# FFN down-projection: staging of the weight tiles and the look-ahead schedule for operand preparation

A Trainium2 kernel in Tile, reviewed for correctness before it was run.

## The reference

~~~python
import math
import jax, jax.numpy as jnp
from jax import lax
import numpy as np
D_MODEL = 1024
BATCH = 1
SEQ = 1024
DEPTH = 2
N_EVEN = (DEPTH + 1) // 2
N_ODD = DEPTH // 2
QBLK = 128
EPS = 1e-6
MASK_VALUE = -1e30
A_WIDTH = D_MODEL // 2
A_HEAD_DIM = 64
A_HEADS = A_WIDTH // (2 * A_HEAD_DIM)
B_WIDTH = D_MODEL - A_WIDTH
POOL_WINDOWS = (2, 4, 8, 16)
B_GROUPS = len(POOL_WINDOWS)
B_GROUP_DIM = B_WIDTH // B_GROUPS
AB_IN = 3 * A_WIDTH + B_WIDTH
C_HEAD_DIM = 64
C_Q_HEADS = D_MODEL // C_HEAD_DIM
C_KV_HEADS = 2
C_GROUP = C_Q_HEADS // C_KV_HEADS
C_WINDOW = 128
C_IN = (C_Q_HEADS + 2 * C_KV_HEADS) * C_HEAD_DIM
D_FF = 2816
CONV_W = 3
kernel_name = "hybrid_diffattn_pool_swa_sink_convffn"
def rms_norm(x, g):
    xf = x.astype(jnp.float32)
    y = xf * lax.rsqrt(jnp.mean(xf * xf, axis=-1, keepdims=True) + EPS)
    return (y * g.astype(jnp.float32)).astype(x.dtype)
def alibi_slopes(n):
    return 2.0 ** (-8.0 * jnp.arange(1, n + 1, dtype=jnp.float32) / n)
def diff_attention(q, k, v, lam, lam_init, sub_g):
    B, S = q.shape[0], q.shape[1]
    nb = S // QBLK
    scale = A_HEAD_DIM ** -0.5
    slopes = alibi_slopes(A_HEADS)
    kf = k.astype(jnp.float32)
    vf = v.astype(jnp.float32)
    key_pos = jnp.arange(S)
    qb = q.reshape(B, nb, QBLK, A_HEADS, 2, A_HEAD_DIM).transpose(1, 0, 2, 3, 4, 5)
    def block(args):
        qi, i = args
        qpos = i * QBLK + jnp.arange(QBLK)
        rel = (qpos[:, None] - key_pos[None, :]).astype(jnp.float32)
        bias = jnp.where(rel[None] >= 0, -slopes[:, None, None] * rel[None], MASK_VALUE)
        s = jnp.einsum('bqhmd,bkhmd->bhmqk', qi.astype(jnp.float32), kf) * scale + bias[None, :, None]
        p = jax.nn.softmax(s, axis=-1)
        attn = p[:, :, 0] - lam * p[:, :, 1]
        return jnp.einsum('bhqk,bkhe->bqhe', attn, vf)
    o = lax.map(block, (qb, jnp.arange(nb)))
    o = o.transpose(1, 0, 2, 3, 4).reshape(B, S, A_HEADS, 2 * A_HEAD_DIM)
    o = rms_norm(o, sub_g) * (1.0 - lam_init)
    return o.reshape(B, S, A_WIDTH)
def pool_mixer(u, w_group, scale):
    B, S = u.shape[0], u.shape[1]
    uf = u.astype(jnp.float32)
    cs = jnp.pad(lax.cumsum(uf, axis=1), ((0, 0), (1, 0), (0, 0)))
    pos = jnp.arange(S)
    outs = []
    for g, w in enumerate(POOL_WINDOWS):
        lo_c, hi_c = g * B_GROUP_DIM, (g + 1) * B_GROUP_DIM
        csg = cs[:, :, lo_c:hi_c]
        start = jnp.maximum(pos + 1 - w, 0)
        win_sum = csg[:, 1:] - csg[:, start]
        cnt = jnp.minimum(pos + 1, w).astype(jnp.float32)
        outs.append(win_sum / cnt[None, :, None] - uf[:, :, lo_c:hi_c])
    pooled = jnp.stack(outs, axis=2)
    mixed = jnp.einsum('bsgc,gcd->bsgd', pooled, w_group.astype(jnp.float32))
    return mixed.reshape(B, S, B_WIDTH) * scale.astype(jnp.float32)
def sliding_window_attention(q, k, v, sinks):
    B, S = q.shape[0], q.shape[1]
    nb = S // QBLK
    scale = C_HEAD_DIM ** -0.5
    slopes = alibi_slopes(C_Q_HEADS).reshape(C_KV_HEADS, C_GROUP)
    sink = sinks.astype(jnp.float32).reshape(C_KV_HEADS, C_GROUP)[None, :, :, None, None]
    pad = ((0, 0), (QBLK, 0), (0, 0), (0, 0))
    kp = jnp.pad(k.astype(jnp.float32), pad)
    vp = jnp.pad(v.astype(jnp.float32), pad)
    qb = q.reshape(B, nb, QBLK, C_KV_HEADS, C_GROUP, C_HEAD_DIM).transpose(1, 0, 2, 3, 4, 5)
    a_idx = jnp.arange(QBLK)[:, None]
    j_idx = jnp.arange(2 * QBLK)[None, :]
    rel = QBLK + a_idx - j_idx
    alibi = -slopes[:, :, None, None] * rel.astype(jnp.float32)
    def block(args):
        qi, i = args
        kb = lax.dynamic_slice_in_dim(kp, i * QBLK, 2 * QBLK, axis=1)
        vb = lax.dynamic_slice_in_dim(vp, i * QBLK, 2 * QBLK, axis=1)
        key_pos = (i - 1) * QBLK + j_idx
        valid = (rel >= 0) & (rel < C_WINDOW) & (key_pos >= 0)
        bias = jnp.where(valid, alibi, MASK_VALUE)
        s = jnp.einsum('bqhgd,bkhd->bhgqk', qi.astype(jnp.float32), kb) * scale + bias
        m = jnp.maximum(jnp.max(s, axis=-1, keepdims=True), sink)
        p = jnp.exp(s - m)
        denom = jnp.sum(p, axis=-1, keepdims=True) + jnp.exp(sink - m)
        return jnp.einsum('bhgqk,bkhd->bqhgd', p / denom, vb)
    o = lax.map(block, (qb, jnp.arange(nb)))
    return o.transpose(1, 0, 2, 3, 4, 5).reshape(B, S, C_Q_HEADS * C_HEAD_DIM)
def diff_pool_layer(x, layer_idx, norm_g, w_in, q_g, k_g, lam_p, sub_g, w_group, pool_scale, w_out):
    B, S = x.shape[0], x.shape[1]
    proj = rms_norm(x, norm_g) @ w_in
    q, k, v, u = jnp.split(proj, [A_WIDTH, 2 * A_WIDTH, 3 * A_WIDTH], axis=-1)
    q = rms_norm(q.reshape(B, S, A_HEADS, 2, A_HEAD_DIM), q_g)
    k = rms_norm(k.reshape(B, S, A_HEADS, 2, A_HEAD_DIM), k_g)
    v = v.reshape(B, S, A_HEADS, 2 * A_HEAD_DIM)
    lam_init = 0.8 - 0.6 * math.exp(-0.3 * layer_idx)
    lp = lam_p.astype(jnp.float32)
    lam = jnp.exp(jnp.sum(lp[0] * lp[1])) - jnp.exp(jnp.sum(lp[2] * lp[3])) + lam_init
    a_out = diff_attention(q, k, v, lam, lam_init, sub_g)
    b_out = pool_mixer(u, w_group, pool_scale)
    mix = jnp.concatenate([a_out.astype(jnp.float32), b_out], axis=-1).astype(x.dtype)
    return x + mix @ w_out
def swa_layer(x, norm_g, w_in, q_g, k_g, sinks, w_out):
    B, S = x.shape[0], x.shape[1]
    proj = rms_norm(x, norm_g) @ w_in
    kv_w = C_KV_HEADS * C_HEAD_DIM
    q, k, v = jnp.split(proj, [C_Q_HEADS * C_HEAD_DIM, C_Q_HEADS * C_HEAD_DIM + kv_w], axis=-1)
    q = rms_norm(q.reshape(B, S, C_KV_HEADS, C_GROUP, C_HEAD_DIM), q_g)
    k = rms_norm(k.reshape(B, S, C_KV_HEADS, C_HEAD_DIM), k_g)
    v = v.reshape(B, S, C_KV_HEADS, C_HEAD_DIM)
    o = sliding_window_attention(q, k, v, sinks).astype(x.dtype)
    return x + o @ w_out
def conv_glu_ffn(x, norm_g, w_up, conv_w, conv_b, w_down):
    S = x.shape[1]
    h = rms_norm(x, norm_g) @ w_up
    hp = jnp.pad(h, ((0, 0), (CONV_W - 1, 0), (0, 0)))
    c = conv_b
    for j in range(CONV_W):
        c = c + conv_w[j] * hp[:, j:j + S]
    gate, up = jnp.split(c, 2, axis=-1)
    return x + (jax.nn.silu(gate) * up) @ w_down
def setup_inputs(seed: int = 0) -> dict:
    key = jax.random.key(seed)
    ks = jax.random.split(key, 24)
    f32 = jnp.float32
    nrm = lambda k, shape, s: jax.random.normal(k, shape, f32) * s
    return {
        "x": nrm(ks[0], (BATCH, SEQ, D_MODEL), 1.0),
        "ab_norm": 1.0 + nrm(ks[1], (N_EVEN, D_MODEL), 0.02),
        "ab_w_in": nrm(ks[2], (N_EVEN, D_MODEL, AB_IN), D_MODEL ** -0.5),
        "a_q_norm": 1.0 + nrm(ks[3], (N_EVEN, A_HEAD_DIM), 0.02),
        "a_k_norm": 1.0 + nrm(ks[4], (N_EVEN, A_HEAD_DIM), 0.02),
        "a_lambda": nrm(ks[5], (N_EVEN, 4, A_HEAD_DIM), 0.1),
        "a_sub_norm": 1.0 + nrm(ks[6], (N_EVEN, 2 * A_HEAD_DIM), 0.02),
        "b_w_group": nrm(ks[7], (N_EVEN, B_GROUPS, B_GROUP_DIM, B_GROUP_DIM), B_GROUP_DIM ** -0.5),
        "b_scale": 1.0 + nrm(ks[8], (N_EVEN, B_WIDTH), 0.1),
        "ab_w_out": nrm(ks[9], (N_EVEN, A_WIDTH + B_WIDTH, D_MODEL), (A_WIDTH + B_WIDTH) ** -0.5),
        "c_norm": 1.0 + nrm(ks[10], (N_ODD, D_MODEL), 0.02),
        "c_w_in": nrm(ks[11], (N_ODD, D_MODEL, C_IN), D_MODEL ** -0.5),
        "c_q_norm": 1.0 + nrm(ks[12], (N_ODD, C_HEAD_DIM), 0.02),
        "c_k_norm": 1.0 + nrm(ks[13], (N_ODD, C_HEAD_DIM), 0.02),
        "c_sinks": nrm(ks[14], (N_ODD, C_Q_HEADS), 0.5),
        "c_w_out": nrm(ks[15], (N_ODD, C_Q_HEADS * C_HEAD_DIM, D_MODEL), (C_Q_HEADS * C_HEAD_DIM) ** -0.5),
        "f_norm": 1.0 + nrm(ks[16], (DEPTH, D_MODEL), 0.02),
        "f_w_up": nrm(ks[17], (DEPTH, D_MODEL, 2 * D_FF), D_MODEL ** -0.5),
        "f_conv": nrm(ks[18], (DEPTH, CONV_W, 2 * D_FF), CONV_W ** -0.5),
        "f_conv_b": nrm(ks[19], (DEPTH, 2 * D_FF), 0.02),
        "f_w_down": nrm(ks[20], (DEPTH, D_FF, D_MODEL), D_FF ** -0.5),
    }
def reference(x, ab_norm, ab_w_in, a_q_norm, a_k_norm, a_lambda, a_sub_norm, b_w_group, b_scale,
              ab_w_out, c_norm, c_w_in, c_q_norm, c_k_norm, c_sinks, c_w_out,
              f_norm, f_w_up, f_conv, f_conv_b, f_w_down):
    for layer in range(DEPTH):
        if layer % 2 == 0:
            e = layer // 2
            x = diff_pool_layer(x, layer, ab_norm[e], ab_w_in[e], a_q_norm[e], a_k_norm[e],
                                a_lambda[e], a_sub_norm[e], b_w_group[e], b_scale[e], ab_w_out[e])
        else:
            o = layer // 2
            x = swa_layer(x, c_norm[o], c_w_in[o], c_q_norm[o], c_k_norm[o], c_sinks[o], c_w_out[o])
        x = conv_glu_ffn(x, f_norm[layer], f_w_up[layer], f_conv[layer], f_conv_b[layer], f_w_down[layer])
    return x
_drawn_inputs = setup_inputs
def setup_inputs(seed=0):
    import zlib
    import numpy as np
    out = dict(_drawn_inputs(seed))
    spreads = {}
    factors = {'a_q_norm': 5.07,
     'a_k_norm': 6.421,
     'a_sub_norm': 5.006,
     'c_norm': 8.0,
     'c_q_norm': 8.0,
     'c_k_norm': 8.0,
     'f_norm': 3.395,
     'f_conv_b': 3.419,
     'c_sinks': 64.0}
    for name, (base, spread) in spreads.items():
        noise = np.random.default_rng([zlib.crc32(name.encode()), seed]).standard_normal(out[name].shape)
        drawn = base * np.exp(spread * noise) if base else spread * noise
        out[name] = __import__('jax').numpy.asarray(drawn.astype(out[name].dtype))
    for name, factor in factors.items():
        out[name] = (out[name] * factor).astype(out[name].dtype)
    return out
~~~

## The kernel before

This version passed the check below.

Parts that the change does not touch are left out, as marked.

~~~python
import math
from contextlib import ExitStack
from itertools import islice
import numpy as np
import concourse.bacc as _bacc
import concourse.bass as bass
import concourse.tile as tile
from concourse import mybir
from concourse.bass_utils import run_bass_kernel_spmd as _run
from concourse._compat import with_exitstack
F32 = mybir.dt.float32
F32R = mybir.dt.float32r
I32 = mybir.dt.int32
AF = mybir.ActivationFunctionType
ALU = mybir.AluOpType
AX = mybir.AxisListType
P = 128
D = 1024
S = 1024
ND = D // P
NB = S // P
HALF = 512
NF = 22
EPS = 1e-6
BIG = 1e30
AH = 4
LAM_INIT = 0.8 - 0.6 * math.exp(-0.3 * 0)
WINDOWS = (2, 4, 8, 16)
NG = 4
RATES_A = (0.75, 0.75, 0.7, 1.5)
RATES_C = (0.6, 0.6, 0.6, 1.5)
SPLIT_A = 20
SPLIT_C = 2
RATE_OUT = 1.3
TAIL0 = 1
SLOT = 2 * P + 1
PRE_C = 6
PRE_G = (0, 0, 1, 0)
O_DVE = 0
CLAIM2 = 1
CLAIM = 1
TAIL1 = 6
UPB = 'qd'
CH = 1
X0 = 2
SQ = 2
W0 = 1
W1 = 1
ACC_DVE = ()
LO_IN = 0
LO_UP = 0
LO_OUT = 0
EARLY = 4
AHEAD = 3
FETCH = 9
PAR_NORM = 0
PAR_AQ, PAR_AK, PAR_SUB, PAR_CQ, PAR_CK = 32, 33, 34, 35, 36
PAR_BS = 37
PAR_SINK = 41
PAR_N = 57
class Trunk:
    def __init__(self, ctx, tc, I, out):
        self.tc, self.nc, self.I, self.out = tc, tc.nc, I, out
        mk = lambda name, bufs, **k: ctx.enter_context(tc.tile_pool(name=name, bufs=bufs, **k))
        self.pc = mk("const", 1)
        self.pt = mk("small", 4)
        self.pa = mk("acts", 1)
        self.ps = mk("psum", 1, space=bass.MemoryType.PSUM)
        self.pd = mk("spill", 1, space=bass.MemoryType.DRAM)
        self.n = 0
        self.scope = None
        ctx.callback(self.leave)
    BUFS = {"x": 8, "xg": 16, "rbc": 1, "wr": 2, "ws": 8}
    MIX_A = {"t": 5, "g": 9}
    MIX_C = {"t": 4, "g": 10}
    UP = {"snap": 4, "T": 12}
    DOWN = {"b": 11, "r": 3}
    def enter(self, bufs):
        self.leave()
        self.n += 1
        self.scope = self.tc.tile_pool(name=f"scope_{self.n}", bufs=1, reuse_waits="tile")
        self.pr, self.bufs = self.scope.__enter__(), bufs
    def leave(self):
        if self.scope is not None:
            self.scope.__exit__(None, None, None)
            self.scope = None
    def big(self, tag, dt=F32, shape=(P, 1024)):
        self.n += 1
        pool, bufs = (self.pa, self.BUFS) if tag in self.BUFS else (self.pr, self.bufs)
        return pool.tile(list(shape), dt, name=f"{tag}_{self.n}", tag=tag, bufs=bufs[tag])
    def half(self, dt=F32, shape=(P, 512)):
        self.n += 1
        return self.pa.tile(list(shape), dt, name=f"hf_{self.n}", tag="hf", bufs=4)
    def small(self, cols, tag, dt=F32, bufs=2):
        self.n += 1
        return self.pt.tile([P, cols], dt, name=f"{tag}_{self.n}", tag=tag, bufs=bufs)
    BANKS = {"s": 3, "q": 3, "d": 2}
    def bank(self, tag="q"):
        self.n += 1
        return self.ps.tile([P, 512], F32, name=f"ps{tag}_{self.n}", tag="ps" + tag, bufs=self.BANKS[tag])
    def mm3(self, out, pairs):
        k = 0
        n = 3 * len(pairs)
        for (ah, al), (bh, bl) in pairs:
            for a, b in ((ah, bh), (ah, bl), (al, bh)):
                self.nc.tensor.matmul(out, a, b, start=(k == 0), stop=(k == n - 1))
                k += 1
    def urgent(self, offset=4000):
        return self.tc.high_priority(offset=offset)
    def split(self, raw, hi, lo, eng=None):
        nc = self.nc
        nc.scalar.activation(hi, raw, AF.Copy)
        (eng or nc.vector).tensor_tensor(out=lo, in0=raw, in1=hi.bitcast(F32), op=ALU.subtract)
    def weave(self, main, side, rate):
        credit = 0.0
        for cost in main:
            credit += cost * rate
            while credit > 0:
                step = next(side, None)
                if step is None:
                    break
                credit -= step
    @staticmethod
    def drain(gen):
        for _ in gen:
            pass
    def load_split(self, src, tag="ws", shape=(P, 1024), eng=None, stage="wr"):
        nc = self.nc
        raw = self.big(stage, F32, shape)
        nc.sync.dma_start(raw[:], src)
        hi = self.big(tag, F32R, shape)
        lo = self.big(tag, F32R, shape)
        with self.urgent():
            self.split(raw[:], hi[:], lo[:], eng or nc.gpsimd)
        return hi, lo
    def rsqrt(self, out, z, cols, eng=None):
        nc = self.nc
        eng = eng or nc.vector
        tag = "v" if eng is nc.vector else "p"
        seed = self.small(cols, "seed" + tag, I32, bufs=1)
        nc.vector.tensor_scalar(seed[:], z.bitcast(I32), -0.5, float(0x5F3759DF), ALU.mult, ALU.add)
        nc.vector.tensor_scalar(z, z, -0.5, None, ALU.mult)
        y = seed[:].bitcast(F32)
        for it in range(3):
            t = self.small(cols, "nt" + tag, bufs=1)
            eng.tensor_tensor(out=t[:], in0=y, in1=y, op=ALU.mult)
            eng.tensor_tensor(out=t[:], in0=t[:], in1=z, op=ALU.mult)
            dst = self.small(cols, "ny" + tag)[:] if it < 2 else out
            if eng is nc.vector:
                eng.scalar_tensor_tensor(out=dst, in0=t[:], scalar=1.5, in1=y, op0=ALU.add, op1=ALU.mult)
            else:
                eng.tensor_scalar(t[:], t[:], 1.5, None, ALU.add)
                eng.tensor_tensor(out=dst, in0=t[:], in1=y, op=ALU.mult)
            y = dst
    def setup(self):
        nc, I = self.nc, self.I
        c = lambda name, cols, dt=F32: self.pc.tile([P, cols], dt, name=name, tag=name)
        self.cnt = c("cnt", 16)
        nc.sync.dma_start(self.cnt[:], I["counts"])
        nc.vector.reciprocal(self.cnt[:], self.cnt[:])
        self.gq = c("gq", 2)
        nc.vector.tensor_scalar(self.gq[:, 0:1], self.par[:, PAR_AQ:PAR_AQ + 1], -0.125, None, ALU.mult)
        nc.vector.tensor_scalar(self.gq[:, 1:2], self.par[:, PAR_CQ:PAR_CQ + 1], -0.125, None, ALU.mult)
        self.subg = c("subg", 1)
        nc.vector.tensor_scalar(
            self.subg[:], self.par[:, PAR_SUB:PAR_SUB + 1], 1.0 - LAM_INIT, None, ALU.mult)
        self.nsink = c("nsink", 16)
        nc.vector.tensor_scalar(
            self.nsink[:], self.par[:, PAR_SINK:PAR_SINK + 16], -1.0, None, ALU.mult)
    def setup_lambda(self):
        nc, I = self.nc, self.I
        c = lambda name, cols: self.pc.tile([P, cols], F32, name=name, tag=name)
        lam = self.half()
        nc.sync.dma_start(lam[:, :256], I["lam"])
        lp = lam[:, :256].rearrange("p (a b d) -> p a b d", a=2, b=2)
        pv = lam[:, 256:384].rearrange("p (a d) -> p a d", a=2)
        nc.vector.tensor_tensor(out=pv, in0=lp[:, :, 0, :], in1=lp[:, :, 1, :], op=ALU.mult)
        ls = c("lamsum", 2)
        nc.vector.tensor_reduce(ls[:], pv, axis=AX.X, op=ALU.add)
        le = c("lamexp", 2)
        nc.scalar.activation(le[:], ls[:], AF.Exp)
        self.neglam = c("neglam", 1)
        nc.vector.scalar_tensor_tensor(
            out=self.neglam[:], in0=le[:, 1:2], scalar=LAM_INIT, in1=le[:, 0:1],
            op0=ALU.subtract, op1=ALU.subtract)
    def norm_begin(self, idx, rbc=True):
        self.nidx = idx
        self.nxg = [(self.big("xg", F32R), self.big("xg", F32R)) for _ in range(ND)]
        self.nacc = [None, None]
        self.nr = self.small(NB, "r", bufs=2)
        self.nrbc = self.big("rbc") if rbc else None
    def norm_feed(self, d, h, x):
        nc = self.nc
        sl = slice(h * HALF, (h + 1) * HALF)
        g = self.par[:, PAR_NORM + 8 * self.nidx + d:PAR_NORM + 8 * self.nidx + d + 1]
        hi, lo = self.nxg[d]
        nc.scalar.activation(hi[:, sl], x, AF.Copy, scale=g)
        nc.vector.scalar_tensor_tensor(
            out=lo[:, sl], in0=x, scalar=g, in1=hi[:, sl].bitcast(F32), op0=ALU.mult, op1=ALU.subtract)
        sq = self.half()
        nc.scalar.activation(sq[:], x, AF.Square)
        if d == 0:
            self.nacc[h] = sq
        else:
            acc = self.nacc[h]
# ... lines 206 to 229 left out
    def contract(self, ws, gs, x, after=None, banks="dq", halves=(0, 1)):
# ... lines 231 to 234 left out
        for n, (d, h) in enumerate(order):
                yield 0.65 * len(ws)
                po = self.bank(banks[n % len(banks)])
                self.mm3(po[:], [((wh[:, d * P:(d + 1) * P], wl[:, d * P:(d + 1) * P]), g(h))
                                 for (wh, wl), g in zip(ws, gs)])
                xs = x[d][:, h * HALF:(h + 1) * HALF]
                with self.urgent():
                    nc.vector.tensor_tensor(out=xs, in0=po[:], in1=xs, op=ALU.add)
                if after is not None:
# ... lines 244 to 255 left out
    def scaled_feed(self, x):
        nc = self.nc
        def after(d, h, xs):
            with self.urgent(8000):
                if d is not None:
                    nc.scalar.dma_start(self.nspill[d * P:(d + 1) * P, h * HALF:(h + 1) * HALF], xs)
# ... lines 262 to 278 left out
    def ffn_up(self, layer, x, gd):
# ... lines 280 to 282 left out
        conv = self.pc.tile([P, 8 * NF], F32, name=f"conv_{self.n}", tag="conv", bufs=1)
        nc.sync.dma_start(conv[:], I["conv"][layer])
        HL = (P, 2, HALF)
        def load(i, tags=("wr", "x")):
            raws = [self.big(tag) for tag in tags]
            for k, raw in enumerate(raws):
                nc.sync.dma_start(raw[:], I["w_up"][layer, 2 * i + k])
            return raws
        def operand(raw):
            op = self.big("ws", F32R, HL)
            self.split2(raw, op)
            return op
        def product(bank, pairs, start=True, open=False):
            n, k = 3 * 4 * len(pairs), 0
            for op, bs in pairs:
                for d in range(4):
# ... lines 299 to 315 left out
            nc.scalar.activation(c[:], c[:], AF.Silu)
            return c
        def finish(cg, cu, i):
            nc.vector.tensor_tensor(out=cu[:], in0=cg[:], in1=cu[:], op=ALU.mult)
            nc.sync.dma_start(gd[i * P:(i + 1) * P, :], cu[:])
        B = [[[xg[4 * kh + d][h] for d in range(4)] for h in range(2)] for kh in range(2)]
        h0, h1 = slice(0, HALF), slice(HALF, S)
        ops, hrs = {}, {}
        raws = {0: load(0, ("wr", "wr")), 1: load(1, ("T", "T"))}
        def weights(i):
            ops[i] = [[operand(raws[i][k][:, sl]) for sl in (h0, h1)] for k in range(2)]
        def plain(i, h, k, bank, tag):
            po = self.bank(bank)
            product(po, [(ops[i][k][kh], B[kh][h]) for kh in range(2)])
            if h == 0:
                hrs[i, k] = self.big(tag)
            sl = slice(h * HALF, (h + 1) * HALF)
            nc.scalar.activation(hrs[i, k][:, sl], po[:], AF.Copy)
        with self.urgent():
            weights(0)
        plain(0, 0, 0, "s", "T")
        with self.urgent():
            weights(1)
        plain(0, 0, 1, "s", "T")
        plain(1, 0, 0, "s", "T")
        plain(1, 0, 1, "q", "T")
        raws[2] = load(2, ("wr", "wr"))
        plain(0, 1, 0, "s", "T")
        plain(0, 1, 1, "q", "T")
        weights(2)
        plain(1, 1, 0, "s", "T")
        plain(1, 1, 1, "q", "T")
        T1, T2, T3, T4 = [], [], [], []
        sub = lambda out, a, b: nc.vector.tensor_tensor(out=out, in0=a, in1=b, op=ALU.subtract)
        for d in range(4):
            x11, x12, x21, x22 = x[d][:, h0], x[d][:, h1], x[d + 4][:, h0], x[d + 4][:, h1]
            sub(x11, x12, x11)
            sub(x12, x22, x12)
            sub(x22, x22, x11)
            sub(x21, x21, x22)
        for i in range(2):
            finish(gate(hrs[i, 0], i, "T"), convolve(hrs[i, 1], 2 * i + 1, "T"), i)
        for d in range(4):
            x11, x12, x22 = x[d][:, h0], x[d][:, h1], x[d + 4][:, h1]
            for dst, src, tag in ((T1, x11, "T"), (T2, x22, "T"), (T3, x12, "T")):
                t = self.big(tag, F32R, HL)
                self.split2(src, t)
                dst.append(t)
        for h, k, bank in ((0, 0, "s"), (1, 0, "q"), (0, 1, "s"), (1, 1, "q")):
            plain(2, h, k, bank, "x")
        for d in range(4):
            t = self.big("xg", F32R, HL)
            self.split2(x[d + 4][:, h0], t)
            T4.append(t)
        finish(gate(hrs[2, 0], 2, "x"), convolve(hrs[2, 1], 5, "x"), 2)
        first = 3
        RIGHT = {1: B[0][0], 2: B[1][0], 3: B[1][1], 4: T4, 5: T1, 6: T2, 7: T3}
        seq = [(1, first), (2, first)]
        for i in range(first, NF):
            seq += [(6, i), (5, i), (7, i)]
            seq += [(1, i + 1)] if i + 1 < NF else []
            seq += [(4, i)]
            seq += [(2, i + 1)] if i + 1 < NF else []
            seq += [(3, i)]
        st = {}
        def total(a, b, op):
            t = self.half()
            nc.vector.tensor_tensor(out=t[:], in0=a, in1=b, op=op)
            return t
        def prepare(p, i):
            s = st.setdefault(i, {})
            rg, ru = raws[i]
            if p == 1:
                src = rg[:, h0]
            elif p == 2:
                src = rg[:, h1]
            elif p == 6:
                s["S1"] = total(ru[:, h0], ru[:, h1], ALU.add)
                s["S2"] = total(s["S1"][:], rg[:, h0], ALU.subtract)
                src = s["S2"][:]
            elif p == 5:
                src = s["S1"][:]
            elif p == 7:
                src = total(rg[:, h0], ru[:, h0], ALU.subtract)[:]
            elif p == 4:
                src = ru[:, h1]
            else:
                src = total(rg[:, h1], s["S2"][:], ALU.subtract)[:]
            s[p] = operand(src)
        def snap(bank):
            t = self.big("snap", F32, (P, HALF))
            nc.scalar.activation(t[:], bank[:], AF.Copy)
            return t
        def add(out, a, bank):
            nc.vector.tensor_tensor(out=out, in0=a[:], in1=bank[:], op=ALU.add)
        def step(p, i):
            s = st[i]
            run = lambda bank, start, open: product(bank, [(s[p], RIGHT[p])], start, open)
            if p == 1:
                s["X"] = self.bank("s")
                run(s["X"], True, True)
                with self.urgent():
                    s["u1"] = snap(s["X"])
            elif p == 6:
                run(s["X"], False, True)
                with self.urgent():
                    s["u2"] = snap(s["X"])
            elif p == 7:
                run(s["X"], False, True)
                with self.urgent():
                    u3 = snap(s["X"])
                    s["up"] = self.big("x")
                    add(s["up"][:, h1], u3, s["Y"])
            elif p == 4:
                run(s["X"], False, True)
                with self.urgent():
                    nc.scalar.activation(s["up"][:, h0], s["X"][:], AF.Copy)
                s["cu"] = convolve(s["up"], 2 * i + 1, "x")
            elif p == 2:
                z = self.bank("d")
                run(z, True, False)
                with self.urgent():
                    s["gt"] = self.big("x")
                    add(s["gt"][:, h0], s["u1"], z)
            elif p == 5:
                s["Y"] = self.bank("q")
                run(s["Y"], True, True)
            else:
                run(s["Y"], False, True)
                with self.urgent():
                    add(s["gt"][:, h1], s["u2"], s["Y"])
                finish(gate(s["gt"], i, "x"), s["cu"], i)
        raws[first], raws[first + 1] = load(first), load(first + 1)
        ahead = 7
        for n in range(ahead):
            prepare(*seq[n])
        for n, (p, i) in enumerate(seq):
            step(p, i)
            if n + ahead < len(seq):
                prepare(*seq[n + ahead])
            if p == 6 and i + 2 < NF:
                raws[i + 2] = load(i + 2)
    def ffn_down(self, layer, xs, gd, after, begin=lambda part: None):
        nc, I = self.nc, self.I
        w = I["w_down"][layer]
        K = NF // 2
        lo, hi = slice(0, HALF), slice(HALF, S)
        HL = (P, 2, HALF)
        seq = [(p, k) for p in (1, 5, 6, 3, 7, 2, 4) for k in range(K)]
        pairs = {1: (0, lo), 6: (0, lo), 3: (K, lo), 2: (K, lo), 4: (K, hi)}
        raws, ops = {}, {}
        stages = {p: ("r", "wr", "r", "wr", "r") for p in (5, 6, 3, 7, 2)}
        stages[1], stages[4] = ("wr", "wr", "r", "r", "r"), ("r",)
        taken = dict.fromkeys(stages, 0)
        def stage(p):
            t = self.big(stages[p][taken[p] % len(stages[p])], F32, HL)
            taken[p] += 1
            return t
        def fetch(p, k):
            if p in pairs:
                if k % 2 == 0:
                    t, n = stage(p), min(2, K - k)
                    off, cols = pairs[p]
                    nc.sync.dma_start(
                        t[:, :n, :], w[off + k:off + k + n, :, cols].rearrange("i p c -> p i c"))
                    raws[p, k], raws[p, k + 1] = t[:, 0, :], t[:, 1, :]
                return
            t = stage(p)
            first, second = ((k, hi), (K + k, hi)) if p == 5 else ((k, lo), (k, hi))
            for n, (row, cols) in enumerate((first, second)):
                nc.sync.dma_start(t[:, n, :], w[row, :, cols])
            raws[p, k] = t[:, 0, :], t[:, 1, :]
        g = lambda i, cols: gd[i * P:(i + 1) * P, cols]
        b1 = [self.half() for _ in range(EARLY)]
        for k in range(EARLY):
            nc.gpsimd.dma_start(b1[k][:], g(k, hi))
        bb = [self.big("b") for _ in range(K)]
        cc = [self.big("xg") for _ in range(K)]
        b11, b21 = [t[:, lo] for t in bb], [t[:, hi] for t in bb]
        b12, b22 = [t[:, lo] for t in cc], [t[:, hi] for t in cc]
        held = [self.big("xg") for _ in range(5)] + [self.big("rbc")]
        sums = [held[k // 2][:, (k % 2) * HALF:(k % 2 + 1) * HALF] for k in range(K)]
        x = [self.big("x") for _ in range(ND)]
        for k in range(EARLY, K):
            nc.gpsimd.dma_start(b11[k], g(k, hi))
        for k in range(K):
            if k < EARLY:
                nc.gpsimd.dma_start(b11[k], g(k, hi))
            nc.gpsimd.dma_start(b12[k], g(k, lo))
        for d in range(ND):
            nc.gpsimd.dma_start(x[d][:], xs[d * P:(d + 1) * P, :])
        for k in range(K):
            nc.gpsimd.dma_start(b22[k], g(K + k, lo))
        for k in range(K):
            nc.gpsimd.dma_start(b21[k], g(K + k, hi))
        def combine(out, a, b, op=ALU.subtract):
            nc.vector.tensor_tensor(out=out, in0=a, in1=b, op=op)
            return out
        def operand(src):
            op = self.big("ws", F32R, HL)
            self.split2(src, op)
            return op
        def prepare(p, k):
            r = raws.pop((p, k))
            with self.urgent(9000):
                if p == 1:
                    l, m = r, b1[k][:] if k < EARLY else b11[k]
                elif p == 5:
                    l = combine(sums[k], r[0], r[1], ALU.add)
                    m = combine(b11[k], b12[k], b11[k])
                elif p == 6:
                    l = combine(sums[k], sums[k], r)
                    m = combine(b11[k], b22[k], b11[k])
                elif p == 3:
                    l, m = combine(sums[k], r, sums[k]), b22[k]
                elif p == 7:
                    l = combine(r[0], r[0], r[1])
                    m = combine(b22[k], b22[k], b12[k])
                elif p == 2:
                    l, m = r, b21[k]
                else:
                    l, m = r, combine(b21[k], b21[k], b11[k])
                ops[p, k] = operand(l), operand(m)
        banks = {}
        def multiply(p, k, m):
            a, b = ops[p, k]
            opens, closes = p in (1, 5, 2) and k == 0, p in (3, 2, 4) and k == K - 1
            ah, al = (a[:, t, m * P:(m + 1) * P] for t in range(2))
            for n, (l, r) in enumerate(((ah, b[:, 0, :]), (ah, b[:, 1, :]), (al, b[:, 0, :]))):
                nc.tensor.matmul(banks[p][m][:], l, r, start=opens and n == 0, stop=closes and n == 2,
                                 skip_group_check=p != 2)
        def product(p):
            if p in (1, 5, 2):
                banks[p] = [self.bank(t) for t in ("ssqd" if p == 1 else "sqqd")]
            else:
                banks[p] = banks[5] if p == 3 else banks[1]
            n0 = seq.index((p, 0))
            last = K - 2 if p == 4 else K
            for k in range(last):
                for m in range(4):
                    multiply(p, k, m)
                lead(n0 + k)
            for m in range(4):
                for k in range(last, K):
                    multiply(p, k, m)
            d0 = 4 if p in (5, 7, 4) else 0
            cols = hi if p in (1, 2, 4) else lo
            for m in range(4):
                xm = x[d0 + m][:, cols]
                with self.urgent(12000):
                    nc.vector.tensor_tensor(out=xm, in0=banks[p][m][:], in1=xm, op=ALU.add)
        def done(d0, h):
            for d in range(d0, d0 + 4):
                after(d, h, x[d][:, h * HALF:(h + 1) * HALF])
        def lead(n):
            if n + FETCH < len(seq):
                fetch(*seq[n + FETCH])
            if n + AHEAD < len(seq):
                prepare(*seq[n + AHEAD])
        for n in range(FETCH):
            fetch(*seq[n])
        for n in range(AHEAD):
            prepare(*seq[n])
        for p in (1, 5, 6, 3):
            product(p)
        begin(0)
        done(0, 0)
        product(7)
        done(4, 0)
        after(None, 0, None)
        product(2)
        begin(1)
        done(0, 1)
        def rest():
            product(4)
            done(4, 1)
            after(None, 1, None)
            return
            yield
        return rest()
    def in_weights(self, src, eng=None):
        return [self.load_split(src[k], shape=(P, 4, 256), eng=eng) for k in range(2)]
    def in_tokens(self, w, xg, b, bank):
        po = self.bank(bank)
        out = po[:, 0:256]
        n = 0
        for d in range(ND):
            wh, wl = w[d // 4]
            xh, xl = (t[:, b * P:(b + 1) * P] for t in xg[d])
            for a, m in ((xh, wh), (xh, wl), (xl, wh)):
                self.nc.tensor.matmul(out, a, m[:, d % 4, :], start=(n == 0), stop=(n == 23))
                n += 1
        return out, po[:, 256:]
    def head_stats(self, po, sq, ms, raw):
        nc = self.nc
        with self.urgent():
            nc.scalar.activation(raw, po, AF.Copy)
            nc.scalar.activation(sq, po, AF.Square)
            nc.vector.tensor_reduce(
                ms, sq.rearrange("p (g e) -> p g e", e=64), axis=AX.X, op=ALU.add)
    def head_norm(self, ms, r, k, raws, blocks):
        nc = self.nc
        cols = NB * k
        msv = ms[:].rearrange("p (b k) -> p b k", k=k)
        rb = r[:, :, None].to_broadcast([P, NB, k])
        z = self.small(cols, "hz", bufs=1)
        zv = z[:].rearrange("p (b k) -> p b k", k=k)
        eng = nc.gpsimd
        eng.tensor_tensor(out=zv, in0=msv, in1=rb, op=ALU.mult)
        eng.tensor_tensor(out=zv, in0=zv, in1=rb, op=ALU.mult)
        eng.tensor_scalar(z[:], z[:], 1.0 / 64, EPS, ALU.mult, ALU.add)
        R = self.small(cols, "hr", bufs=1)
        self.rsqrt(R[:], z[:], cols, eng)
        Rv = R[:].rearrange("p (b k) -> p b k", k=k)
        eng.tensor_tensor(out=Rv, in0=Rv, in1=rb, op=ALU.mult)
        for i, raw in enumerate(raws):
            v = raw[:].rearrange("p (b k e) -> p b k e", b=blocks, k=k)
            nc.vector.tensor_tensor(
                out=v, in0=v,
                in1=Rv[:, i * blocks:(i + 1) * blocks, :, None].to_broadcast([P, blocks, k, 64]),
                op=ALU.mult)
    def stack_q(self, get, gain, dsts):
        nc = self.nc
        for h in range(2):
            pt = self.bank()
            for b in range(4):
                nc.tensor.transpose(pt[:, b * P:(b + 1) * P], get(4 * h + b), self.idn[:])
            sl = slice(h * HALF, (h + 1) * HALF)
            for m, dst in enumerate(dsts):
                rows, other = slice(m * 64, (m + 1) * 64), slice((1 - m) * 64, (2 - m) * 64)
                nc.scalar.activation(dst[rows, sl], pt[rows, :], AF.Copy, scale=gain[rows, :])
                nc.vector.scalar_tensor_tensor(
                    out=dst[other, sl], in0=pt[rows, :], scalar=gain[rows, :], in1=dst[rows, sl].bitcast(F32),
                    op0=ALU.mult, op1=ALU.subtract)
    def stack_k(self, get, gain, his, los):
        nc = self.nc
        for h in range(2):
            pt = self.bank()
            for b in range(4):
                nc.tensor.transpose(pt[:, b * P:(b + 1) * P], get(4 * h + b), self.idn[:])
            sl = slice(h * HALF, (h + 1) * HALF)
            for m, hi in enumerate(his):
                rows, other = slice(m * 64, (m + 1) * 64), slice((1 - m) * 64, (2 - m) * 64)
                nc.scalar.activation(hi[rows, sl], pt[rows, :], AF.Copy, scale=gain[rows, :])
                nc.scalar.activation(hi[other, sl], pt[rows, :], AF.Copy, scale=gain[rows, :])
                lo = los[m % len(los)]
                nc.vector.scalar_tensor_tensor(
                    out=lo[rows, sl], in0=pt[rows, :], scalar=gain[rows, :], in1=hi[rows, sl].bitcast(F32),
                    op0=ALU.mult, op1=ALU.subtract)
                if len(los) > 1:
                    nc.scalar.activation(lo[other, sl], lo[rows, sl].bitcast(F32), AF.Copy)
    def scores(self, out, m, q, k, qs, ks):
        nc = self.nc
        his, los = k
        lo = los[m % len(los)]
        rows = slice(0, P) if len(los) > 1 else slice(m * 64, (m + 1) * 64)
        nc.tensor.matmul(out, q[:, qs], his[m][:, ks], start=True, stop=False)
        nc.tensor.matmul(out, q[rows, qs], lo[rows, ks], start=False, stop=True)
    def project_qk(self, w, norm, raws, bank="d", tag="x"):
        xg, r, _ = norm
        raws += [self.big(tag), self.big("x")]
        if CLAIM:
            for raw in raws:
                self.claim(raw)
        ms = self.small(NB * 4, "hms", bufs=2)
        for b in range(NB):
            po, sq = self.in_tokens(w, xg, b, bank)
            self.head_stats(po, sq, ms[:, 4 * b:4 * b + 4],
                            raws[b // 4][:, (b % 4) * 256:(b % 4 + 1) * 256])
            if b == NB - 1:
                self.head_norm(ms, r, 4, raws, 4)
            yield 2.6
    def project_v(self, w, norm, raws, tag="x", bank="d"):
        xg, r, _ = norm
        raws += [self.big(tag), self.big("x")]
        for b in range(NB):
            po, _ = self.in_tokens(w, xg, b, bank)
            with self.urgent():
                self.nc.scalar.activation(
                    raws[b // 4][:, (b % 4) * 256:(b % 4 + 1) * 256], po, AF.Copy, scale=r[:, b:b + 1])
            yield 2.6
    def split_v(self, raws, h):
        vs = []
        for i in range(2):
            v = self.big("g", F32R, (P, 4, 2, P))
            src = raws[i][:].rearrange("p (b h e) -> p b h e", b=4, h=2)[:, :, h, :]
            self.split(src, v[:, :, 0, :], v[:, :, 1, :])
            vs.append(v)
        return vs
    def a_attend(self, h, raws, vs, o, before, tails):
        nc, I = self.nc, self.I
        tab = self.big("t")
        nc.sync.dma_start(tab[:], I["tab_a"][h])
        q = [self.big("g", F32R) for _ in range(2)]
        k = ([self.big("g", F32R) for _ in range(2)], [self.big("g", F32R) for _ in range(2)])
        get = lambda o: (lambda b: raws[b // 4][:, (b % 4) * 256 + o:(b % 4) * 256 + o + P])
        self.stack_q(get(0), self.gq[:, 0:1], q)
        self.stack_k(get(P), self.par[:, PAR_AK:PAR_AK + 1], *k)
        yield 8.0
        ms = self.small(NB, "oms")
        ls = self.small(2 * NB, "ls")
        for j in range(NB):
            n = (j + 1) * P
            if j == TAIL0:
                before()
            if j == TAIL1 - CH:
                self.a_norm(o, ms, ls, 0, nc.gpsimd)
            if j == TAIL1:
                self.a_turn(o, 0)
                yield 1.0
            l = ls[:, 2 * j:2 * j + 2]
            ps = []
# ... lines 728 to 782 left out
    def a_norm(self, o, ms, ls, c, eng):
# ... lines 784 to 790 left out
        R = self.small(4, "oR")
# ... lines 792 to 868 left out
    def claim(self, t):
        self.nc.gpsimd.memset(t[:, 0:1] if len(t.shape) == 2 else t[:, 0, 0:1], 0.0)
    def split_half(self, m, pair, h):
        sl = slice(h * HALF, (h + 1) * HALF)
# ... lines 873 to 890 left out
    def layer_a(self, w, norm, bd, after):
        I = self.I
# ... lines 893 to 927 left out
        def project_out():
# ... lines 929 to 931 left out
            for ks in ((4, 5, 6, 7), (0, 1)):
                ws, ms = [], []
                for k in ks:
                    ws.append(self.load_split(I["a_out"][k]))
                    if k < 4:
                        ms.append(am[k])
                        continue
                    raw = self.big("wr")
                    nc.sync.dma_start(raw[:], bd[(k - 4) * P:(k - 3) * P, :])
                    ms.append(self.split_mix(raw, "xg"))
# ... lines 942 to 970 left out
    def c_project_kv(self, w, norm, bank="s"):
# ... lines 972 to 987 left out
        return k, (vh, vl)
    def c_stack(self, raws, tag):
        q = [self.big(tag, F32R) for _ in range(4)]
        for t in range(2):
            get = lambda b: raws[b // 4][:, (b % 4) * 256 + t * P:(b % 4) * 256 + (t + 1) * P]
            self.stack_q(get, self.gq[:, 1:2], (q[t], q[2 + t]))
        return q
# ... lines 995 to 1057 left out
    def layer_c(self, w0, norm, rest, xd, after):
        I = self.I
# ... lines 1060 to 1118 left out
    def feed(self, spill=None):
        def after(d, h, xs):
            with self.urgent(8000):
                if d is None:
                    self.norm_stats(h)
# ... lines 1124 to 1129 left out
    def run(self):
        I = self.I
        xd = [self.pd.tile([D, S], F32, name=f"xd{i}", tag=f"xd{i}") for i in range(3)]
        gd = [self.pd.tile([NF * P, S], F32, name=f"gd{i}", tag=f"gd{i}") for i in range(2)]
# ... lines 1134 to 1137 left out
        self.par = self.pc.tile([P, PAR_N], F32, name="par", tag="par")
# ... lines 1139 to 1141 left out
        for i in range(4):
            self.load_half(I["xT"], x, 0, 2 * i, 2 * i + 2)
            w.append(self.load_split(I["a_u"][i], eng=self.nc.vector, stage="wr" if i < 2 else "t"))
        self.idn = self.pc.tile([P, P], F32, name="idn", tag="idn")
        self.nc.sync.dma_start(self.idn[:], I["ident"])
# ... lines 1147 to 1154 left out
        bd = self.pd.tile([512, S], F32, name="bd", tag="bd")
# ... lines 1156 to 1183 left out
def _constants():
# ... lines 1185 to 1198 left out
    counts = np.tile(np.arange(1, 17, dtype=np.float32)[None], (P, 1))
    return tab_a, tab_c.reshape(NG, P, 1024), counts, np.eye(P, dtype=np.float32)
def kernel(x, ab_norm, ab_w_in, a_q_norm, a_k_norm, a_lambda, a_sub_norm, b_w_group, b_scale,
           ab_w_out, c_norm, c_w_in, c_q_norm, c_k_norm, c_sinks, c_w_out,
           f_norm, f_w_up, f_conv, f_conv_b, f_w_down):
    A = lambda a: np.asarray(a)
    C = np.ascontiguousarray
# ... lines 1206 to 1247 left out
    for i, (k, v) in enumerate(ins.items()):
        aps[k] = nc.dram_tensor(f"in_{i}_dram", v.shape, mybir.dt.from_np(v.dtype), kind="ExternalInput").ap()
    out = nc.dram_tensor("out_0_dram", (D, S), F32, kind="ExternalOutput").ap()
    with tile.TileContext(nc, schedule_with_timeline_sim=True) as tc:
        trunk_kernel(tc, aps, out)
    nc.finalize()
# ... lines 1254 to 1256 left out
~~~

## The change

The change deepens the software pipeline of `ffn_down`. Weight fetches now run 14 steps ahead instead of 9. The old `prepare` is divided into `gather`, which forms the vector sums and differences 8 steps ahead, and a higher-priority `prepare`, which splits them into high and low parts 3 steps ahead. The first product stages its weights in two "wr" and four "x" tiles instead of reusing the three "r" tiles, so all six of its paired loads can be in flight at once and the matmuls start without waiting for slots.

~~~diff
--- before.py
+++ after.py
@@ -51,9 +51,10 @@
 LO_UP = 0
 LO_OUT = 0
 EARLY = 4
 AHEAD = 3
-FETCH = 9
+LEAD = 8
+FETCH = 14
 PAR_NORM = 0
 PAR_AQ, PAR_AK, PAR_SUB, PAR_CQ, PAR_CK = 32, 33, 34, 35, 36
 PAR_BS = 37
 PAR_SINK = 41
@@ -462,11 +463,11 @@
         lo, hi = slice(0, HALF), slice(HALF, S)
         HL = (P, 2, HALF)
         seq = [(p, k) for p in (1, 5, 6, 3, 7, 2, 4) for k in range(K)]
         pairs = {1: (0, lo), 6: (0, lo), 3: (K, lo), 2: (K, lo), 4: (K, hi)}
-        raws, ops = {}, {}
+        raws, parts, ops = {}, {}, {}
         stages = {p: ("r", "wr", "r", "wr", "r") for p in (5, 6, 3, 7, 2)}
-        stages[1], stages[4] = ("wr", "wr", "r", "r", "r"), ("r",)
+        stages[1], stages[4] = ("wr", "wr", "x", "x", "x", "x"), ("r",)
         taken = dict.fromkeys(stages, 0)
         def stage(p):
             t = self.big(stages[p][taken[p] % len(stages[p])], F32, HL)
             taken[p] += 1
@@ -514,9 +515,9 @@
         def operand(src):
             op = self.big("ws", F32R, HL)
             self.split2(src, op)
             return op
-        def prepare(p, k):
+        def gather(p, k):
             r = raws.pop((p, k))
             with self.urgent(9000):
                 if p == 1:
                     l, m = r, b1[k][:] if k < EARLY else b11[k]
@@ -534,8 +535,12 @@
                 elif p == 2:
                     l, m = r, b21[k]
                 else:
                     l, m = r, combine(b21[k], b21[k], b11[k])
+            parts[p, k] = l, m
+        def prepare(p, k):
+            l, m = parts.pop((p, k))
+            with self.urgent(12000):
                 ops[p, k] = operand(l), operand(m)
         banks = {}
         def multiply(p, k, m):
             a, b = ops[p, k]
@@ -561,20 +566,24 @@
             d0 = 4 if p in (5, 7, 4) else 0
             cols = hi if p in (1, 2, 4) else lo
             for m in range(4):
                 xm = x[d0 + m][:, cols]
-                with self.urgent(12000):
+                with self.urgent(15000):
                     nc.vector.tensor_tensor(out=xm, in0=banks[p][m][:], in1=xm, op=ALU.add)
         def done(d0, h):
             for d in range(d0, d0 + 4):
                 after(d, h, x[d][:, h * HALF:(h + 1) * HALF])
         def lead(n):
             if n + FETCH < len(seq):
                 fetch(*seq[n + FETCH])
+            if n + LEAD < len(seq):
+                gather(*seq[n + LEAD])
             if n + AHEAD < len(seq):
                 prepare(*seq[n + AHEAD])
         for n in range(FETCH):
             fetch(*seq[n])
+        for n in range(LEAD):
+            gather(*seq[n])
         for n in range(AHEAD):
             prepare(*seq[n])
         for p in (1, 5, 6, 3):
             product(p)
~~~

## The check

The check is the build for the chip, then a run in the instruction-level simulator with its race detector on. The run must end, and the outputs must be finite and agree with the reference within bounds. The ways it can end:

A. it passes
B. a data race: two accesses to the same memory (SBUF, PSUM or DRAM) that nothing orders, a PSUM bank conflict among them
C. a semaphore race: a wait that different increments can meet, or an increment or clear that is not ordered with a wait and can change what the wait sees
D. deadlock or hang: instructions wait on each other for ever, whether the build finds the cycle, the simulator stops, or the run times out
E. NaN or inf turns up in an output or on the way
F. wrong values: finite, but they differ from the reference by more than the check allows
G. a read of memory that was never written or still holds another tile's data, or an access out of bounds
H. the build refuses the kernel: no space, an operand or instruction that the hardware rules do not allow, or a check of the builder such as low-precision accumulation
I. the chip stops the program with an error

## The review, before the run

**Slots of tag "x" (least trusted).** `BUFS` still gives `"x": 8`. `ffn_down` allocates `x = [self.big("x") for _ in range(ND)]`, which is eight tiles. It writes them with `nc.gpsimd.dma_start(x[d][:], xs[d * P:(d + 1) * P, :])`. These writes stand in the code before `for n in range(FETCH): fetch(*seq[n])`.

The new `stages[1] = ("wr", "wr", "x", "x", "x", "x")` adds four more "x" tiles in those fetches. K is 11, so product 1 has six paired loads, at k = 0, 2, 4, 6, 8 and 10. Loads 0 and 2 take "wr"; loads 4, 6, 8 and 10 take "x".

A tile gets its slot at its first write, and tiles of one tag are first written in code order. The eight residual tiles therefore come first and fill all eight slots. The ninth "x" tile, for (1, 4), must wait until a residual tile is released.

- The first residual tiles to be released are `x[0..3]`, whose last use is `done(0, 1)` after `product(2)`. `x[4..7]` live until `done(4, 1)`.
- Those tiles also receive product 1: `nc.vector.tensor_tensor(out=xm, in0=banks[p][m][:], in1=xm, op=ALU.add)` with d0 = 0 and `cols = hi`.
- That add needs `banks[1]` complete over k = 0..10, hence `ops[1, 4]`, hence `raws[1, 4]`, hence the DMA that waits for the slot.

The cycle is: slot, release of `x[0]`, add of product 1, matmul (1, 4), fetch (1, 4), slot. Slots left from `ffn_up` do not help, because the residual tiles stand first in line for them. The residual loads run on the gpsimd queue and the fetches on sync, but the queue does not change the order within the tag. The old list used "r" (3 slots) and "wr" (2 slots), which turn over as operands are prepared, so it had no such cycle.

**In-place operands.** `gather` overwrites `b11`, `b22`, `b21` and `sums` five steps before the matching `prepare`. The overwrite for the same k is in a later product, at least 11 indices on. `prepare` of index i is emitted at n = i-3 and `gather` of i+11 at n = i+3. Every reader is recorded before the overwrite, and Tile orders the two. Safe.

**Dictionary bookkeeping.** `lead` runs for n = 0..74 once each, since product 4 stops at `last = K - 2`. Gathers cover 0..7 and then 8..76; prepares cover 0..2 and then 3..76. The fetch lead of 14 exceeds 8, and a paired fetch at even k fills k+1. No `pop` misses a key.

**"r" and "wr" in later products.** Products 5 and 7 use five slots, one tile per step. Fetch j waits for tile j-5. In product 7 that tile is held by `l` until `prepare(j-5)`, which is emitted after `gather(j)`. `prepare` has the higher priority and `gather(j)` is not ready, so the scheduler can place `prepare` first. It is tight, but no cycle is forced.

**"ws".** There are 8 slots and two operands per step, so four steps are in flight with AHEAD = 3. This is unchanged and fits.

**"xg".** `cc` has 11 tiles and `held` has 5, 16 in all. Earlier gathers do not raise the count.

**PSUM.** Bank lists, start and stop flags are unchanged. Only the priority of the evacuating add moves, from 12000 to 15000.

**Shapes and numerics.** An "x" tile of (P, 2, 512) F32 has the same bytes as (P, 1024). The arithmetic is the same operations on the same operands.

Chances: A 7%, B 1%, C 0.5%, D 87%, E 0.5%, F 1%, G 1%, H 1.5%, I 0.5%.

Forecast: D

## The result

The version deadlocked.

~~~text
DeadlockException: Deadlock detected!
Tile wr_1659_8793 (needed by I-8794, InstDMACopy from kernel.py::480) is waiting for a slot of tag 'wr' of pool 'acts' (bufs=2); all of that tag's slots are held by wr_1627_8553, wr_1641_8645.
Tile x_1581_8282 (needed by I-8283, InstDMACopy from kernel.py::480) is waiting for a slot of tag 'x' of pool 'acts' (bufs=8); all of that tag's slots are held by x_1571_8218, x_1572_8219, x_1573_8220, x_1574_8221, x_1575_8222, x_1576_8223, x_1577_8224, x_1578_8225.
Tile rbc_1861_10109 (needed by I-10111, InstMemset from kernel.py::879) is waiting for a slot of tag 'rbc' of pool 'acts' (bufs=1); all of that tag's slots are held by rbc_1570_8217.
Tile r_1651_8729 (needed by I-8730, InstDMACopy from kernel.py::480) is waiting for a slot of tag 'r' of pool 'scope_1538' (bufs=3); all of that tag's slots are held by r_1622_8511, r_1636_8603, r_1646_8687.
If the tiles on a line above must be live at the same time, raise bufs= for their tag or give some of them another tag.
  line 1260, in kernel: with tile.TileContext(nc, schedule_with_timeline_sim=True) as tc:
~~~

## The repair

A later version passed the same check. Against the failing version:

~~~diff
--- before.py
+++ after.py
@@ -490,31 +490,18 @@
         b1 = [self.half() for _ in range(EARLY)]
         for k in range(EARLY):
             nc.gpsimd.dma_start(b1[k][:], g(k, hi))
         bb = [self.big("b") for _ in range(K)]
         cc = [self.big("xg") for _ in range(K)]
         b11, b21 = [t[:, lo] for t in bb], [t[:, hi] for t in bb]
         b12, b22 = [t[:, lo] for t in cc], [t[:, hi] for t in cc]
         held = [self.big("xg") for _ in range(5)] + [self.big("rbc")]
         sums = [held[k // 2][:, (k % 2) * HALF:(k % 2 + 1) * HALF] for k in range(K)]
-        x = [self.big("x") for _ in range(ND)]
-        for k in range(EARLY, K):
-            nc.gpsimd.dma_start(b11[k], g(k, hi))
-        for k in range(K):
-            if k < EARLY:
-                nc.gpsimd.dma_start(b11[k], g(k, hi))
-            nc.gpsimd.dma_start(b12[k], g(k, lo))
-        for d in range(ND):
-            nc.gpsimd.dma_start(x[d][:], xs[d * P:(d + 1) * P, :])
-        for k in range(K):
-            nc.gpsimd.dma_start(b22[k], g(K + k, lo))
-        for k in range(K):
-            nc.gpsimd.dma_start(b21[k], g(K + k, hi))
         def combine(out, a, b, op=ALU.subtract):
             nc.vector.tensor_tensor(out=out, in0=a, in1=b, op=op)
             return out
         def operand(src):
             op = self.big("ws", F32R, HL)
             self.split2(src, op)
             return op
         def gather(p, k):
             r = raws.pop((p, k))
@@ -575,18 +562,31 @@
         def lead(n):
             if n + FETCH < len(seq):
                 fetch(*seq[n + FETCH])
             if n + LEAD < len(seq):
                 gather(*seq[n + LEAD])
             if n + AHEAD < len(seq):
                 prepare(*seq[n + AHEAD])
         for n in range(FETCH):
             fetch(*seq[n])
+        for k in range(EARLY, K):
+            nc.gpsimd.dma_start(b11[k], g(k, hi))
+        for k in range(K):
+            if k < EARLY:
+                nc.gpsimd.dma_start(b11[k], g(k, hi))
+            nc.gpsimd.dma_start(b12[k], g(k, lo))
+        x = [self.big("x") for _ in range(ND)]
+        for d in range(ND):
+            nc.gpsimd.dma_start(x[d][:], xs[d * P:(d + 1) * P, :])
+        for k in range(K):
+            nc.gpsimd.dma_start(b22[k], g(K + k, lo))
+        for k in range(K):
+            nc.gpsimd.dma_start(b21[k], g(K + k, hi))
         for n in range(LEAD):
             gather(*seq[n])
         for n in range(AHEAD):
             prepare(*seq[n])
         for p in (1, 5, 6, 3):
             product(p)
         begin(0)
         done(0, 0)
         product(7)
~~~

## Which parts matter

Each of these was run through the same check:

- only the part of the repair at lines 584 to 584 (from `for n in range(LEAD):`) of the failing version: passed the check

## Why

**The fault.** The line `stages[1], stages[4] = ("wr", "wr", "x", "x", "x", "x"), ("r",)` puts four of product 1's six paired weight loads into tag "x". `BUFS` gives that tag eight slots. `x = [self.big("x") for _ in range(ND)]` already needs all eight, and its tiles are first written by `nc.gpsimd.dma_start(x[d][:], xs[d * P:(d + 1) * P, :])`, above `for n in range(FETCH):`.

**The names, counted.** `self.n` rises by one per tile. From `scope_1538`:

- the `b1` halves are 1539–1542, `bb` 1543–1553, `cc` 1554–1564
- `held` is 1565–1569 plus `rbc_1570`
- the residual tiles are 1571–1578
- the fetches of (1,0) and (1,2) are wr 1579 and 1580, and (1,4) is `x_1581`

So the holders `x_1571` to `x_1578` are the residual tiles, and they come first in code order. The waiter `x_1581_8282` is the staging tile of (1,4), and it comes later.

**The cycle.**

1. The DMA for (1,4) waits for a residual tile to be released.
2. No residual tile is released before its last use. For `x[0..3]` that is in `done(0, 1)`; for `x[4..7]` it is in `done(4, 1)`. Both come after product 1.
3. Product 1 adds into `x[0..3]` from banks that need k = 0 to 10, so it needs `ops[1, 4]`.
4. That operand needs the DMA of step 1.

**The other three lines follow from this.** Continuing the count, with two "ws" tiles per `prepare` and four banks each for products 1 and 5, lands exactly on the printed numbers.

- "r": the holders are (6,0), (6,4) and (6,8), fetched in `lead(8)`, `lead(12)` and `lead(16)`. The later waiter, `r_1651`, is (6,10) in `lead(18)`.
- "wr": the holders are (6,2) and (6,6), from `lead(10)` and `lead(14)`. The later waiter, `wr_1659`, is (3,2) in `lead(21)`.

A product 6 tile is freed once `combine(sums[k], sums[k], r)` has run for each step it holds, and that must follow the read of `sums[k]` by `prepare(5, k)`. The "ws" tiles of that `prepare` stand behind those of (1,4), which is stuck.

`rbc_1570` is the last `held` tile. `rbc_1861` comes later, at the `claim` memset, and waits behind the stalled phase.

**What repairs it.** The run of the part at line 584 alone passed. That part allocates and loads the residual tiles after the fetch loop. The staging tiles then stand ahead of the residual tiles that are used. They are freed by `prepare(1, k)`, which needs nothing from `x`, and the residual loads follow into the other four slots and the freed ones. This cures the cycle; it does not hide it.

In that run the old block was still present. Its eight "x" tiles were written and never read, because the name `x` was bound again, so nothing kept their slots. The other part, which deletes the old block, is therefore not needed to pass. It removes duplicate tiles and duplicate loads.

**Not settled.** No run moves only the `x` lines and leaves the `b11`, `b12`, `b22` and `b21` loads in place, or restores the old `stages[1]`, or raises `"x"` to 12. FETCH = 14, LEAD = 8, the gather/prepare division and the new priorities all stay in the version that passed, as does the new `stages[1]`, so none of them makes the kernel fail once the order is mended; no run tries them with the old order and the old `stages[1]`. The body of `split2` is left out, but the count fits only if it takes no number.

## On a chip

The fault never reaches a chip as it stands, because the exception is raised while the kernel is built, at `with tile.TileContext(nc, schedule_with_timeline_sim=True) as tc:`. The wait is real and no mere objection of the checker: the code's own dependencies close the circle, and the Trainium skill's page "Debugging Trainium Hangs" lists an unsatisfiable set of dependencies as a cause of kernel hangs. A program made to obey these waits would therefore hang; that was not run.

## The review in hindsight

The review was right in letter and in cause. The deciding step was counting slots against first writes: "The eight residual tiles therefore come first and fill all eight slots. The ninth "x" tile, for (1, 4), must wait until a residual tile is released." It then followed the release back through the product 1 add to the same fetch. The tool named exactly that pair, with `x_1571` to `x_1578` as holders and `x_1581` as waiter.

It also rightly set aside the queue ("the queue does not change the order within the tag").

It treated "r" and "wr" as tight but free of a forced cycle. The tool lists both tags, but the holders and waiters count out to products 6 and 3, stalled behind (1,4). The run of the line 584 part passed with the same stage lists for every product after the first, so that judgement stands. No real flaw shows.

## What to carry to other kernels

When a change lends a tag to a new user, count the tag's slots against every tile already live in it, and list the first writes in code order. A short-lived staging tile placed behind long-lived tiles that fill the tag deadlocks if their release depends on the staged data. Placing the staging tiles' first writes ahead of the long-lived ones can cure this without more slots, as the passing run shows. In a deadlock report with several tags, count the tile numbers back to loop trips: some lines may only be stalled behind the one that closes the cycle.
